# A change to a kernel

A Trainium2 kernel in raw Bass. Each change is traced through the code before it is run; then its result is given, and at the end why.

## The inputs

From the reference program:

~~~python
D_MODEL = 1024
BATCH = 1
SEQ = 256
DEPTH = 2
DEC_BATCH = 8
DEC_SEQ = 4
PAST_LEN = 2048
PAGE_SIZE = 128
N_MIXERS = 2
N_MLSTM_LAYERS = (DEPTH + 1) // 2
N_CMLP_LAYERS = DEPTH // 2
MLSTM_PROJ = 2
MLSTM_INNER = MLSTM_PROJ * D_MODEL
MLSTM_HEADS = 4
MLSTM_HEAD_DIM = MLSTM_INNER // MLSTM_HEADS
QKV_BLOCK = 4
N_QKV_BLOCKS = MLSTM_INNER // QKV_BLOCK
CONV_WIDTH = 4
MLSTM_CHUNK = 64
STAB_INIT = -1e30
CMLP_CHUNK = 128
CMLP_HIDDEN = 4 * D_MODEL
CMLP_HALF = CMLP_HIDDEN // 2
CMLP_GROUPS = 8
CMLP_GROUP_DIM = CMLP_HALF // CMLP_GROUPS
MOE_GROUPS = 4
MOE_EXPERTS_PER_GROUP = 8
MOE_TOP_GROUPS = 1
MOE_TOP_K = 2
MOE_HIDDEN = 512
kernel_name = 'mlstm_gmlp_hier_moe_decoder_step'
~~~

The reference program's inputs, by name, type and shape:

~~~text
x_prompt: float32 [1, 256, 1024]
x_sample: float32 [8, 4, 1024]
state_mlstm_C: float32 [1, 8, 4, 512, 512]
state_mlstm_n: float32 [1, 8, 4, 512]
state_mlstm_m: float32 [1, 8, 4]
state_mlstm_conv: float32 [1, 8, 3, 2048]
norm_mix: float32 [2, 1024]
norm_ffn: float32 [2, 1024]
norm_final: float32 [1024]
mlstm_w_up: float32 [1, 1024, 4096]
mlstm_conv_w: float32 [1, 4, 2048]
mlstm_conv_b: float32 [1, 2048]
mlstm_w_q: float32 [1, 512, 4, 4]
mlstm_w_k: float32 [1, 512, 4, 4]
mlstm_w_v: float32 [1, 512, 4, 4]
mlstm_w_ig: float32 [1, 6144, 4]
mlstm_b_ig: float32 [1, 4]
mlstm_w_fg: float32 [1, 6144, 4]
mlstm_b_fg: float32 [1, 4]
mlstm_skip: float32 [1, 2048]
mlstm_hn_w: float32 [1, 4, 512]
mlstm_w_down: float32 [1, 2048, 1024]
cmlp_w_in: float32 [1, 1024, 4096]
cmlp_b_in: float32 [1, 4096]
cmlp_ln_w: float32 [1, 2048]
cmlp_ln_b: float32 [1, 2048]
cmlp_w_s: float32 [1, 8, 128, 128]
cmlp_b_s: float32 [1, 8, 128]
cmlp_w_out: float32 [1, 2048, 1024]
cmlp_b_out: float32 [1, 1024]
moe_w_rg: float32 [2, 1024, 4]
moe_b_rg: float32 [2, 4]
moe_w_re: float32 [2, 4, 1024, 8]
moe_b_re: float32 [2, 4, 8]
moe_w_gate: float32 [2, 4, 8, 1024, 512]
moe_w_up: float32 [2, 4, 8, 1024, 512]
moe_w_down: float32 [2, 4, 8, 512, 1024]
~~~

## The kernel

This version passes the check below. Parts that the changes do not touch are left out, as marked.

~~~python
from contextlib import ExitStack
import concourse.bass as bass
from concourse import mybir
F32 = mybir.dt.float32
BF16 = mybir.dt.bfloat16
I32 = mybir.dt.int32
ALU = mybir.AluOpType
ACT = mybir.ActivationFunctionType
AX = mybir.AxisListType
P = 128
D = 1024
KD = D // P
NPROMPT = 256
NB = 8
SB = 4
NS = NB * SB
NT = NPROMPT + NS
TOK = [(0, 128), (128, 128), (256, NS)]
INNER = 2048
KI = INNER // P
H = 4
DH = INNER // H
MH = DH // P
XE = 3 + NPROMPT + NB * 7
XS = 3 + NPROMPT
KSCALE = DH ** -0.5
G = 4
EPG = 8
NE = G * EPG
F = 512
MF = F // P
CAP = 64
ROUNDS = -(-NT // CAP)
NSLOT = 2 * NT
SLOTS = NSLOT + CAP
CG = 8
PAGE = 4096
RING = 6
NEG = -1.0e30
ZLAG = 9
UPD = (5, 6, 7, 0)
EARLIER = 1024.0
def build(nc, A, O):
    with ExitStack() as ctx:
        def sb(name, shape, dt=F32):
            return ctx.enter_context(nc.sbuf_tensor(name, shape, dt))
        sems = {}
        def s(name):
            if name not in sems:
                sems[name] = ctx.enter_context(nc.semaphore("s_" + name))
            return sems[name]
        def at(t, off, *dims):
            n = 1
            for d in dims:
                n *= d
            v = t[:, off:off + n]
            if len(dims) == 1:
                return v
            if len(dims) == 2:
                return v.rearrange("p (a b) -> p a b", b=dims[1])
            return v.rearrange("p (a b c) -> p a b c", b=dims[1], c=dims[2])
        B = [ctx.enter_context(nc.psum_tensor(f"bank{i}", [P, 512], F32)) for i in range(8)]
        xT = sb("xT", [P, KD, NT])
        hT = sb("hT", [P, KD, NT])
        ident = sb("ident", [P, P])
        ones = sb("ones", [P, P])
        before = sb("before", [P, P])
        bmask = sb("bmask", [P, 32])
        vecs = sb("vecs", [P, 192])
        wif = sb("wif", [P, 48, 8])
        wr = sb("wr", [P, 2, KD, 36])
# ... lines 72 to 75 left out
        nT = sb("nT", [P, MH, 32])
# ... lines 77 to 98 left out
        xe = at(arena, 0, KI, XE)
# ... lines 100 to 110 left out
        raw_vec = at(arena, 15792, 2, P)
        raw_conv = at(arena, 16048, INNER)
# ... lines 113 to 115 left out
        snum = at(high, 1024, DH)
# ... lines 117 to 133 left out
        wqkv = at(high, 10048 + 576, 4, 48)
        nraw = at(high, 11200, 512)
# ... lines 136 to 164 left out
        V = {}
        vec_rows = [("norm_mix", 16), ("norm_ffn", 16), ("norm_final", 8), ("mlstm_conv_w", 64), ("mlstm_conv_b", 16),
                    ("cmlp_b_out", 8), ("mlstm_skip", 16), ("mlstm_hn_w", 16), ("cmlp_b_in", 32)]
# ... lines 168 to 171 left out
        def vec(name, k):
            return vecs[:, V[name] + k:V[name] + k + 1]
        NORM = [V["norm_mix"], V["norm_ffn"], V["norm_mix"] + 8, V["norm_ffn"] + 8, V["norm_final"]]
        place = {}
        count = [0] * RING
        for key, slots in (("up", [0, 1, 2, 0]), ("C", [(4 + p) % 3 for p in range(16)]), ("z", [2, 0, 1, 3]),
                           ("down", [4, 5, 3, 4]), ("in", [0, 1, 2, 3, 4, 5, 0, 1]), ("out", [2, 3, 4, 5])):
            for j, slot in enumerate(slots):
                count[slot] += 2 if key == "C" else 1
                place[key, j] = (slot, 16 * count[slot])
        def page(key, j):
            return ring[:, place[key, j][0], :]
        def landed(eng, key, j):
            slot, n = place[key, j]
            eng.wait_ge(s(f"page_landed{slot}"), n)
        def expert_pages(j):
            return (ring[:, 2 * j, :].rearrange("p (k f) -> p k f", k=KD),
                    ring[:, 2 * j + 1, :].rearrange("p (k f) -> p k f", k=KD),
                    ring[:, 4 + j, :].rearrange("p (k f) -> p k f", k=MF))
        def sample_view(t):
            return t[:, XS:XE].rearrange("p (b x) -> p b x", x=7)
        block = ctx.enter_context(nc.Block())
        @block.sync
        def _(sp):
            def load(key, j, src, dst=None):
                slot, _ = place[key, j]
                sp.dma_start(page(key, j) if dst is None else dst, src).then_inc(s(f"page_landed{slot}"), 16)
            w_up = A["mlstm_w_up"][0].rearrange("(k p) n -> p k n", p=P)
            w_dn = A["mlstm_w_down"][0].rearrange("(k p) n -> p k n", p=P)
            w_in = A["cmlp_w_in"][0].rearrange("(k p) n -> p k n", p=P)
            w_out = A["cmlp_w_out"][0].rearrange("(k p) n -> p k n", p=P)
            def k8(v):
                return v.rearrange("p (k n) -> p k n", k=KD)
            def k16(v):
                return v.rearrange("p (k n) -> p k n", k=KI)
            def state(t, p, n):
                h, b = p // 4, 2 * (p % 4) + n
                return t[0, b, h].rearrange("(i p) v -> p i v", p=P)
            def cview(p, n):
                return page("C", p)[:, 2048 * n:2048 * n + 2048].rearrange("p (i v) -> p i v", v=DH)
            def load_state(p):
                for n in range(2):
                    load("C", p, state(A["state_mlstm_C"], p, n), cview(p, n))
            for j, (t0, n) in enumerate(TOK):
                src = A["x_prompt"][0, t0:t0 + n, :] if j < 2 else A["x_sample"].rearrange("b s n -> (b s) n")
                sp.dma_start(xtok[0:n, j, :], src).then_inc(s("x_landed"), 16)
            def load_z(j):
                load("z", j, w_up[:, :, 2048 + 512 * j:2560 + 512 * j], k8(page("z", j)))
            for j in range(3):
                load("up", j, w_up[:, :, 512 * j:512 * j + 512], k8(page("up", j)))
            sp.wait_ge(s("xm_mm"), 4)
            load("up", 3, w_up[:, :, 1536:2048], k8(page("up", 3)))
            for p in range(2):
                sp.wait_ge(s("xm_mm"), 4 * (p + 2))
                load_state(p)
            sp.wait_ge(s("xm_mm"), 16)
            load_state(2)
            for p in range(16):
                sp.wait_ge(s("c_new"), 8 * (p + 1))
                for n in range(2):
                    sp.dma_start(state(O["C_s"], p, n), cview(p, n)).then_inc(s("c_stored"), 16)
                sp.wait_ge(s("c_stored"), 32 * (p + 1))
                if p + 3 < 16:
                    load_state(p + 3)
                else:
                    load_z(p - 13)
            sp.wait_ge(s("num_mm"), 2 * H)
            for i in range(2):
                sp.wait_ge(s(f"cp_stored{i}"), 16 * 8)
            sp.wait_ge(s("cv_stored"), 32)
            load_z(3)
            for j in range(4):
                if j == 2:
                    sp.wait_ge(s("z_mm"), 16)
# ... lines 246 to 256 left out
                def turn(it, pair):
                    (g0, u0, d0), (g1, u1, d1) = expert_pages(0), expert_pages(1)
                    for slot, (dst, src, used) in enumerate((
                            (g0, gate, "gu_mm0"), (u0, up, "gu_mm0"), (g1, gate, "gu_mm1"), (u1, up, "gu_mm1"),
                            (d0, down, "y_mm"), (d1, down, "y_mm"))):
                        j = slot // 2 if slot < 4 else slot - 4
                        if slot in before_loop:
                            sp.wait_ge(s(before_loop[slot][0]), before_loop[slot][1])
                        sp.wait_ge(s(used), it)
                        sp.dma_start(dst, src[bass.ds(L * NE + 2 * pair + j, 1)].rearrange("a p k f -> p (a k) f")) \
                            .then_inc(s(f"expert_landed{slot}"), 16)
# ... lines 268 to 302 left out
        def _(pool):
            chain = [0]
            def link(ins):
                chain[0] += 1
                ins.then_inc(s("pool_chain"), 1)
                pool.wait_ge(s("pool_chain"), chain[0])
            def keep(t, pattern, base, mult, fill=0.0, op=ALU.is_ge):
                return pool.affine_select(out=t, in_=t, compare_op=op, fill=fill, base=base,
                                          pattern=pattern, channel_multiplier=mult)
            link(pool.memset(ident[:], 0.0))
            keep(ident[:], [[-1, P]], 0, 1, 1.0, ALU.not_equal).then_inc(s("consts"), 1)
            pool.memset(ones[:], 1.0).then_inc(s("consts"), 1)
            link(pool.memset(bmask[:], 1.0))
            link(keep(bmask[:], [[-4, 32]], 0, 1))
            keep(bmask[:], [[4, 32]], 3, -1).then_inc(s("consts"), 1)
            link(pool.memset(before[:], 1.0))
            keep(before[:], [[1, P]], -1, -1).then_inc(s("consts"), 1)
            pool.memset(xe[:, :, 0:3], 0.0).then_inc(s("consts"), 1)
            link(pool.memset(small[:], 0.0))
            link(pool.memset(eps6, 1e-6))
            pool.memset(eps5, 1e-5).then_inc(s("consts"), 1)
            pool.memset(rows[:], 0.0).then_inc(s("consts"), 1)
            pool.memset(gt[0:96, 0, :], 0.0).then_inc(s("consts"), 1)
            pool.wait_ge(s("consts"), 3)
            pool.wait_ge(s("raw_out"), 7)
            for n in range(3):
                for i in range(4):
                    pool.tensor_tensor(
                        bd[:, n, :, :].rearrange("p m (n d) -> p m n d", d=4)[:, :, :, i],
                        wqkv[:, i, 16 * n:16 * n + 16].unsqueeze(2).to_broadcast([P, KI, 32]),
                        bmask[:].unsqueeze(1).to_broadcast([P, KI, 32]), ALU.mult).then_inc(s("bd"), 1)
            pool.wait_ge(s("gate_part"), KI)
            pool.wait_ge(s("bd"), 12)
            pool.memset(qz, 0.0).then_inc(s("qz_zero"), 1)
            n_in = A["state_mlstm_n"][0].rearrange("b h d -> h b d")
            n_out = O["n_s"][0].rearrange("b h d -> h b d")
            for h in range(2):
# ... lines 340 to 348 left out
            for h in range(H):
# ... lines 350 to 353 left out
                link(keep(es, [[SB, NB], [1, SB]], 0, -1))
                keep(es, [[-SB, NB], [0, SB]], 0, 1).then_inc(s("e_masked"), 1)
                pool.wait_ge(s("ns_out"), h + 1)
                pool.dma_start(n_out[h], nrow[:, h % 2, :]).then_inc(s(f"n_stored{h % 2}"), 16)
# ... lines 358 to 372 left out
                pool.memset(xsT[:, :, NSLOT:SLOTS], 0.0).then_inc(s("xs_pad"), 1)
                if L == 0:
                    pool.wait_ge(s("ws_out"), 2)
                    keep(wsT, [[0, CG], [1, P]], 0, -1).then_inc(s("ws_masked"), 1)
                    pool.wait_ge(s("v_norm"), 3)
                    pool.dma_start(O["v_s"][0].rearrange("b s n -> (b s) n"), vtk[0:NS, 2, :]).then_inc(s("v_stored"), 16)
                    pool.wait_ge(s("v_stored"), 16)
        @block.scalar
        def _(act):
            ld = [0]
            def get(dst, src):
                act.dma_start(dst, src, allow_slow_non_contiguous=True).then_inc(s("raw_landed"), 16)
            for name, n in vec_rows:
                c0 = V[name]
                half, r0 = (0, c0) if c0 < 128 else (1, c0 - 128)
                a = A[name]
                flat = a if len(a.shape) == 1 else a.rearrange({2: "a b -> (a b)", 3: "a b c -> (a b c)"}[len(a.shape)])
                act.dma_start(raw_vec[r0:r0 + n, half, :], flat.rearrange("(r p) -> r p", p=P)) \
                    .then_inc(s("vec_landed"), 16)
            for n, name in enumerate(("mlstm_w_q", "mlstm_w_k", "mlstm_w_v")):
                get(raw_qkv[16 * n:16 * n + 16], A[name][0].rearrange("(m n) c d -> m (n c d)", m=KI))
            for n, name in enumerate(("mlstm_w_ig", "mlstm_w_fg")):
                get(raw_if[0:48, n, :], A[name][0].rearrange("(t p) h -> t (p h)", p=P))
            get(raw_re[0:64], A["moe_w_re"].rearrange("i g (k p) e -> (i g k) (p e)", p=P))
            get(raw_rg[0:16], A["moe_w_rg"].rearrange("i (k p) g -> (i k) (p g)", p=P))
            get(raw_conv[0:24], A["state_mlstm_conv"][0].rearrange("b c n -> (b c) n"))
            get(nraw[0:32], A["state_mlstm_n"][0].rearrange("b h d -> (b h) d"))
            get(m0[:], A["state_mlstm_m"][0].rearrange("b h -> h b"))
            get(gb[:, 0:1], A["mlstm_b_ig"].rearrange("o h -> h o"))
            get(gb[:, 1:2], A["mlstm_b_fg"].rearrange("o h -> h o"))
            for i in range(2):
                get(rbias[:, i, 0:G], A["moe_b_rg"][i:i + 1].to_broadcast([P, G]))
                get(rbias[:, i, G:36], A["moe_b_re"][i:i + 1].rearrange("o g e -> o (g e)").to_broadcast([P, NE]))
            def square(k):
                act.activation(hT[:, k, :], xT[:, k, :], ACT.Square).then_inc(s("sq"), 1)
            def norm(n, x_sem=None, x_before=0):
                if x_sem:
                    for k in range(KD):
                        act.wait_ge(s(x_sem), x_before + k + 1)
                        square(k)
                act.wait_ge(s("ss"), n + 1)
                act.activation(stdv, B[7][:, 0:NT], ACT.Sqrt, bias=eps6, scale=1.0 / D).then_inc(s("std"), 1)
            for k in range(KD):
                act.wait_ge(s("x_tr"), k + 1)
                act.activation(xT[:, k, :], B[k % 2][:, 0:NT], ACT.Copy).then_inc(s("xT"), 1)
                act.wait_ge(s("xT"), k + 1)
                square(k)
            act.wait_ge(s("consts"), 6)
            norm(0)
            for m in range(KI + 1):
                if m < KI:
                    act.wait_ge(s("xm_mm"), m + 1)
                    act.activation(xe[:, m, 3:XS], B[m % 4][:, 0:NPROMPT], ACT.Copy).then_inc(s("xm_out"), 1)
                    act.activation(sample_view(xe[:, m, :])[:, :, 3:7],
                                   B[m % 4][:, NPROMPT:NT].rearrange("p (b s) -> p b s", s=SB),
                                   ACT.Copy).then_inc(s("xm_out"), 1)
                    act.activation(xms[:, m, :], B[m % 4][:, NPROMPT:NT], ACT.Copy).then_inc(s("xm_out"), 1)
                if m > 0:
                    c = m - 1
                    act.wait_ge(s("conv"), c + 1)
                    act.activation(xc[:, c, 0:NPROMPT], ctmp[:, c % 2, 0:NPROMPT], ACT.Silu).then_inc(s("xc"), 1)
                    act.activation(xc[:, c, NPROMPT:NT].rearrange("p (b s) -> p b s", s=SB),
                                   sample_view(ctmp[:, c % 2, :])[:, :, 0:4], ACT.Silu).then_inc(s("xc"), 1)
            for m in range(KI):
                act.wait_ge(s("qkv_mm"), m + 1)
                if m == 0:
                    act.wait_ge(s("raw_out"), 7)
                act.activation(qT[:, m, :], B[m % 2][:, 0:NT], ACT.Copy).then_inc(s("q_out"), 1)
                if m >= 2:
                    act.wait_ge(s("gate_part"), m - 1)
                act.activation(vtr[:, m % 2, :], B[4 + m % 2][:, 0:NT], ACT.Copy).then_inc(s("v_out"), 1)
            act.wait_ge(s("gate_part"), KI)
            act.wait_ge(s("consts"), 8)
            for n in range(3):
                ins = act.activation(gt[32 * n:32 * n + 8, 0, :], B[6][32 * n:32 * n + 8, 0:NT], ACT.Copy)
            ins.then_inc(s("gates_act"), 1)
            act.wait_ge(s("gates_pe"), 1)
            act.activation(gt[0:4, 1, :], B[0][0:4, 0:NT], ACT.Identity, bias=gb[:, 0:1]).then_inc(s("gates_act"), 1)
            act.activation(gt[0:4, 2, :], B[1][0:4, 0:NT], ACT.Identity, bias=gb[:, 1:2]).then_inc(s("gates_act"), 1)
            act.wait_ge(s("gates_dve"), 1)
            act.activation(gt[0:4, 4, :], gt[0:4, 3, :], ACT.Exp, scale=-1.0).then_inc(s("gates_act"), 1)
            act.wait_ge(s("gates_act"), 4)
            act.wait_ge(s("consts"), 2)
            act.activation(gt[0:4, 3, :], gt[0:4, 4, :], ACT.Ln, bias=ones[0:4, 0:1]).then_inc(s("gates_act"), 1)
            act.wait_ge(s("gates_pe"), 2)
            for j, (_, n) in enumerate(TOK):
                b = B[2][0:n, 128 * j:128 * j + 128]
                act.activation(tm[0:n, j, 0:4], b[:, 0:4], ACT.Copy).then_inc(s("tm"), 1)
                act.activation(tm[0:n, j, 4:8], b[:, 32:36], ACT.Exp, scale=-1.0).then_inc(s("tm"), 1)
                act.activation(tm[0:n, j, 8:12], b[:, 96:100], ACT.Exp).then_inc(s("tm"), 1)
            act.activation(decn[:], B[3][0:NB, 0:H], ACT.Exp).then_inc(s("tm"), 1)
            act.wait_ge(s("tm"), 10)
            cst_n = 0
            for h in range(H):
# ... lines 467 to 480 left out
                for j, (_, n) in enumerate(TOK):
                    act.activation(vtok[0:n, j, :], B[4 + j][0:n, :], ACT.Copy).then_inc(s("vtok"), 1)
                for n in range(4):
                    act.wait_ge(s("spread_mm"), 4 * h + n + 1)
                    if n < 2 and h > 0:
                        act.wait_ge(s("parts"), 4 * h)
                    elif n >= 2:
                        act.wait_ge(s("parts"), 4 * h + n - 1)
                    act.activation(y16[:, n % 2, :], B[1 + n][:, :], ACT.Copy).then_inc(s("y1"), 1)
                for i in range(MH):
                    act.wait_ge(s("cp_mm"), 4 * h + i + 1)
                    if cst_n >= 2:
                        act.wait_ge(s(f"cp_stored{i % 2}"), 16 * (cst_n // 2))
                    act.activation(cst[:, i % 2, :], B[5 + i % 2][:, :], ACT.Copy).then_inc(s("cp_out"), 1)
                    act.wait_ge(s("cp_out"), cst_n + 1)
                    act.dma_start(O["C_p"][0, 0, h, 128 * i:128 * i + 128, :], cst[:, i % 2, :]) \
                        .then_inc(s(f"cp_stored{i % 2}"), 16)
                    cst_n += 1
                act.wait_ge(s("np_mm"), h + 1)
                if h > 0:
                    act.wait_ge(s("np_stored"), 16 * h)
                act.activation(nst[:], B[0][0:1, :], ACT.Copy).then_inc(s("np_out"), 1)
                act.wait_ge(s("np_out"), h + 1)
                act.dma_start(O["n_p"][0, :, h, :], nst[:]).then_inc(s("np_stored"), 16)
                act.wait_ge(s("rden"), 2 * h + 1)
                for j in range(2):
                    act.activation(hhp[h][:, j, :], B[1 + j][:, :], ACT.Copy, scale=rden[:, j:j + 1]) \
                        .then_inc(s("hh"), 1)
                act.wait_ge(s("c_mm"), 32 * (h + 1))
                act.activation(snum, B[4][:, :], ACT.Copy).then_inc(s("snum"), 1)
                act.wait_ge(s("num_mm"), 2 * h + 2)
                act.wait_ge(s("rden"), 2 * h + 2)
                act.activation(hhs[h][0:NS], B[4][0:NS, :], ACT.Copy, scale=rden[0:NS, 2:3]).then_inc(s("hh"), 1)
            for m in range(KI):
                act.wait_ge(s("z_mm"), m + 1)
                act.activation(zs[:, m, :], B[m % 4][:, 0:NT], ACT.Silu).then_inc(s("zs"), 1)
                if m == 3:
                    act.wait_ge(s("mv"), 12)
                    act.activation(mvsd, mvsd, ACT.Sqrt, bias=eps5).then_inc(s("hsd"), 1)
            def moe(L, base):
                norm(1 + 2 * L, ("down_add", "out_add")[L])
                for n in range(6):
# ... lines 523 to 538 left out
                with act.Fori(0, rounds * 16) as i:
# ... lines 540 to 545 left out
                    for c in range(2):
                        act.activation(ysb[:, F * c:F * c + F], B[2 + c][:, :], ACT.Copy).then_inc(s("y_out"), 1)
                last = act.value_load(table[0:1, ROUNDS * NE + 2:ROUNDS * NE + 3], min_val=0, max_val=ROUNDS * 16)
                return base + rounds * 16, base + last
# ... lines 550 to 563 left out
            for n in range(6):
                j, c = divmod(n, 2)
                t = TOK[j][1]
                act.wait_ge(s("y_tr"), n + 1)
                act.activation(ytok[0:t, j, 512 * c:512 * c + 512], B[n][0:t, :], ACT.Copy).then_inc(s("y_ready"), 1)
        @block.tensor
        def _(pe):
            mm, tr = pe.matmul, pe.transpose
            def sum_squares(n, k):
                pe.wait_ge(s("sq"), KD * n + k + 1)
                ins = mm(B[7][:, 0:NT], ones[:], hT[:, k, :], start=(k == 0), stop=(k == KD - 1),
                         skip_group_check=True)
                if k == KD - 1:
                    ins.then_inc(s("ss"), 1)
            pe.wait_ge(s("consts"), 1)
            pe.wait_ge(s("x_landed"), 48)
            for k in range(KD):
                if k >= 2:
                    pe.wait_ge(s("xT"), k - 1)
                for j, (t0, n) in enumerate(TOK):
                    ins = tr(B[k % 2][:, t0:t0 + n], xtok[0:n, j, 128 * k:128 * k + 128], ident[0:n, 0:n])
                ins.then_inc(s("x_tr"), 1)
            pe.wait_ge(s("vec_landed"), 16 * len(vec_rows))
            tr(B[2][:, 0:128], raw_vec[:, 0, :], ident[:])
            tr(B[2][:, 128:192], raw_vec[0:64, 1, :], ident[0:64, 0:64]).then_inc(s("raw_tr"), 1)
            pe.wait_ge(s("consts"), 2)
            for k in range(KD):
                sum_squares(0, k)
            pe.wait_ge(s("raw_landed"), 16 * (3 + 2 + 4 + 3 + 4))
            for i in range(4):
                ins = tr(B[3][:, 48 * i:48 * i + 48], raw_qkv[0:48].rearrange("m (p d) -> m p d", d=4)[:, :, i],
                         ident[0:48, 0:48])
            ins.then_inc(s("raw_tr"), 1)
            for n in range(8):
                ins = tr(B[4][:, 48 * n:48 * n + 48],
                         raw_if[0:48, n // 4, :].rearrange("t (p h) -> t p h", h=4)[:, :, n % 4], ident[0:48, 0:48])
            ins.then_inc(s("raw_tr"), 1)
            for e in range(8):
                ins = tr(B[5][:, 64 * e:64 * e + 64], raw_re[0:64].rearrange("m (p e) -> m p e", e=8)[:, :, e],
                         ident[0:64, 0:64])
            ins.then_inc(s("raw_tr"), 1)
            for g in range(4):
                ins = tr(B[6][:, 16 * g:16 * g + 16], raw_rg[0:16].rearrange("m (p g) -> m p g", g=4)[:, :, g],
                         ident[0:16, 0:16])
            ins.then_inc(s("raw_tr"), 1)
            pe.wait_ge(s("xT"), KD)
            for m in range(KI):
                ins = tr(B[1][:, 24 * m:24 * m + 24], raw_conv[0:24, 128 * m:128 * m + 128], ident[0:24, 0:24])
            ins.then_inc(s("raw_tr"), 1)
            for i in range(MH):
                ins = tr(B[0][:, 32 * i:32 * i + 32], nraw[0:32, 128 * i:128 * i + 128], ident[0:32, 0:32])
            ins.then_inc(s("raw_tr"), 1)
            pe.wait_ge(s("raw_out"), 7)
            def dense(key, groups, per, width, kt, rhs, done, freed, first=None, after=None):
                m = 0
                for j in range(groups):
                    landed(pe, key, j)
                    w = page(key, j).rearrange("p (k n) -> p k n", k=kt)
                    for i in range(per):
                        if m >= 4:
                            freed(m - 4)
                        for k in range(kt):
                            if m == 0 and first:
                                first(k)
                            ins = mm(B[m % 4][:, 0:NT], w[:, k, 128 * i:128 * i + 128], rhs(k),
                                     start=(k == 0), stop=(k == kt - 1))
                        ins.then_inc(s(done), 1)
                        if after:
                            after(m)
                        m += 1
            def normed(n):
                return lambda k: pe.wait_ge(s("h_norm"), KD * n + k + 1)
            def squares_behind(n):
                def after(m):
                    if m > 0:
                        sum_squares(n, m - 1)
                    if m == KD - 1:
                        sum_squares(n, m)
                return after
            dense("up", 4, 4, 512, KD, lambda k: hT[:, k, :], "xm_mm", lambda m: pe.wait_ge(s("xm_out"), 3 * m + 3),
                  first=normed(0))
            def gate_part(m):
                pe.wait_ge(s("q_out"), m + 1)
                pe.wait_ge(s("k_out"), m + 1)
                pe.wait_ge(s("v_out"), m + 1)
                for n, src in enumerate((qT[:, m, :], kT[:, m, :], vtr[:, m % 2, :])):
                    ins = mm(B[6][32 * n:32 * n + 8, 0:NT], wif[:, 16 * n + m, :], src,
                             start=(m == 0), stop=(m == KI - 1), skip_group_check=True)
                ins.then_inc(s("gate_part"), 1)
            pe.wait_ge(s("bd"), 12)
            pe.wait_ge(s("xm_out"), 3 * KI)
            for m in range(KI):
                pe.wait_ge(s("xc"), 2 * m + 2)
# ... lines 657 to 702 left out
            for j, (t0, n) in enumerate(TOK):
                tr(B[2][0:n, 128 * j:128 * j + 128], rows[:, t0:t0 + n], ident[:])
            tr(B[3][0:NB, 0:H], catA[0:4, NT:NT + 8], ident[0:4, 0:4]).then_inc(s("gates_pe"), 1)
            pe.wait_ge(s("tm"), 10)
            pe.wait_ge(s("part_masks"), 1)
            for h in range(H):
                if h > 0:
                    pe.wait_ge(s("hh"), 3 * h)
                    pe.wait_ge(s("rden"), 2 * h)
                    pe.wait_ge(s("c_new"), 32 * h)
                mm(B[0][:, 0:NT + 8 + NS], ident[0:4, h:h + 1].to_broadcast([4, P]), catA[:, :],
                   start=True, stop=True).then_inc(s("bc_mm"), 1)
# ... lines 715 to 744 left out
                mm(B[3][:, 1:2], stw[:, 256:384], ones[:, 0:1], start=False, stop=True).then_inc(s("num_mm"), 1)
                mm(B[7][0:NB, :], bmask[0:NS, 0:NB], wk[0:NS, 2, :], start=True, stop=True).then_inc(s("ns_mm"), 1)
                pe.wait_ge(s("cp_out"), MH * h + MH)
                pe.wait_ge(s("qz"), 2 * h + 1)
                for b in range(NB):
# ... lines 750 to 761 left out
                    for i in range(MH):
                        n = (NB * h + b) * MH + i
                        if n >= 4:
                            pe.wait_ge(s("c_new"), n - 3)
                        mm(B[UPD[i]][:, :], wk8[g:g + 32, b // 4, 128 * i:128 * i + 128], v8[g:g + 32, b // 4, :],
                           start=True, stop=True).then_inc(s("c_mm"), 1)
                pe.wait_ge(s("rden"), 2 * h + 1)
                mm(B[3][0:NS, 2:3], stw[0:NS, 384:416], ones[0:NS, 0:1], start=True, stop=False)
                pe.wait_ge(s("qz"), 2 * h + 2)
                for i in range(MH):
                    mm(B[3][0:NS, 2:3], ew[:, 32 * i:32 * i + 32], ones[:, 0:1], start=False, stop=(i == MH - 1))
                pe.wait_ge(s("snum"), h + 1)
                mm(B[4][0:NS, :], fold, snum, start=True, stop=False)
                mm(B[4][0:NS, :], stw[0:NS, 384:416], vtok[0:NS, 2, :], start=False, stop=True) \
                    .then_inc(s("num_mm"), 1)
            pe.wait_ge(s("hh"), 3 * H)
            pe.wait_ge(s("c_new"), 32 * H)
            pe.wait_ge(s("ns_out"), H)
            def hidden(m):
                h, i = divmod(m, MH)
                pe.wait_ge(s("hn"), 3 * h + 3)
                if m >= 2:
                    pe.wait_ge(s("y_in"), m - 1)
                for j, (t0, n) in enumerate(TOK):
                    src = hhp[h][:, j, 128 * i:128 * i + 128] if j < 2 else hhs[h][0:NS, 128 * i:128 * i + 128]
                    ins = tr(B[4 + m % 2][:, t0:t0 + n], src, ident[0:n, 0:n])
                ins.then_inc(s("hn_tr"), 1)
            dense("z", 4, 4, 512, KD, lambda k: hT[:, k, :], "z_mm", lambda m: pe.wait_ge(s("zs"), m + 1),
                  after=lambda m: hidden(m - ZLAG) if m >= ZLAG else None)
            for m in range(KI - ZLAG, KI):
                hidden(m)
            dense("down", 4, 2, 256, KI, lambda k: xc[:, k, :], "down_mm", lambda m: pe.wait_ge(s("down_add"), m + 1),
                  first=lambda k: pe.wait_ge(s("y_mix"), k + 1), after=squares_behind(1))
            def moe(L, base):
                for j, (t0, t) in enumerate(TOK):
# ... lines 797 to 808 left out
                pe.wait_ge(s("router_dve"), 3 * L + 3)
                pe.wait_ge(s("consts"), 4)
                m2 = rt[:, 0:96].rearrange("p (j e) -> p j e", j=3)
                for j, (_, t) in enumerate(TOK):
# ... lines 813 to 886 left out
            def v_by_token(m):
# ... lines 888 to 895 left out
                if m in (5, 9, 13, 17):
                    pe.wait_ge(s("gelu"), 4 * c + 4)
                    for j, (t0, t) in enumerate(TOK):
# ... lines 899 to 903 left out
                        ins.then_inc(s("vtok_mm"), 1)
            dense("in", 8, 4, 512, KD, lambda k: hT[:, k, :], "in_mm", lambda m: pe.wait_ge(s("gelu"), m + 1),
                  first=normed(2), after=v_by_token)
            pe.wait_ge(s("vtk"), 12)
# ... lines 908 to 920 left out
            pe.wait_ge(s("gelu"), 2 * KI)
            dense("out", 4, 2, 256, KI, lambda k: uT[:, k, :], "out_mm", lambda m: pe.wait_ge(s("out_add"), m + 1),
                  first=lambda k: pe.wait_ge(s("mixed"), k + 1), after=squares_behind(3))
            moe(1, turns)
            for n in range(6):
# ... lines 926 to 928 left out
                    if j == 0:
                        normed(4)(4 * c + k)
                    ins = tr(B[n][0:t, 128 * k:128 * k + 128], hT[:, 4 * c + k, t0:t0 + t], ident[:])
                ins.then_inc(s("y_tr"), 1)
        @block.vector
        def _(dve):
            chain = [0]
            def link(ins):
                chain[0] += 1
                ins.then_inc(s("dve_chain"), 1)
                dve.wait_ge(s("dve_chain"), chain[0])
            tt, ts, stt, copy = dve.tensor_tensor, dve.tensor_scalar, dve.scalar_tensor_tensor, dve.tensor_copy
            raws = [
                (vecs[:], B[2][:, 0:192]),
                (wqkv, B[3][:, 0:192].rearrange("p (i m) -> p i m", i=4)),
                (wif[:].rearrange("p t n -> p n t"), B[4][:, 0:384].rearrange("p (n t) -> p n t", n=8)),
                None, None,
                (sample_view_all(xe), B[1][:, 0:384].rearrange("p (m b c) -> p m b c", m=KI, b=NB)),
                (nT[:], B[0][:, 0:128].rearrange("p (i r) -> p i r", i=MH)),
            ]
            def norm(n):
                dve.wait_ge(s("std"), n + 1)
                link(dve.reciprocal(rstd, stdv))
                for k in range(KD):
                    stt(hT[:, k, :], xT[:, k, :], vecs[:, NORM[n] + k:NORM[n] + k + 1], rstd, ALU.mult, ALU.mult) \
                        .then_inc(s("h_norm"), 1)
            for n in range(7):
                dve.wait_ge(s("raw_tr"), n + 1)
                if n == 3:
                    for i in range(2):
                        for g in range(G):
                            ins = copy(wr[:, i, :, G + EPG * g:G + EPG * g + EPG],
                                       B[5][:, :].rearrange("p (e r k) -> p r k e", e=8, r=8)[:, 4 * i + g, :, :])
                elif n == 4:
                    for i in range(2):
                        ins = copy(wr[:, i, :, 0:G],
                                   B[6][:, 0:64].rearrange("p (g i k) -> p i k g", g=4, i=2)[:, i, :, :])
                else:
                    if n == 5:
                        dve.wait_ge(s("consts"), 5)
                    ins = copy(*raws[n])
                ins.then_inc(s("raw_out"), 1)
                if n == 0:
                    dve.wait_ge(s("raw_out"), 1)
                    norm(0)
            dve.wait_ge(s("raw_out"), 7)
            dve.wait_ge(s("consts"), 6)
            dve.tensor_reduce(gfold, ident[:, 0:96].rearrange("p (g c) -> p c g", g=3)[:, 0:8, :], AX.X, ALU.add) \
                .then_inc(s("gfold"), 1)
            W = XE - 3
            for m in range(KI):
                dve.wait_ge(s("xm_out"), 3 * m + 3)
                if m >= 2:
                    dve.wait_ge(s("xc"), 2 * m - 2)
                y = ctmp[:, m % 2, 0:W]
                link(ts(y, xe[:, m, 0:W], vec("mlstm_conv_w", m), vec("mlstm_conv_b", m), ALU.mult, ALU.add))
                for i in range(1, 4):
                    ins = stt(y, xe[:, m, i:i + W], vec("mlstm_conv_w", KI * i + m), y, ALU.mult, ALU.add)
# ... lines 987 to 989 left out
            for m in range(KI):
                dve.wait_ge(s("qkv_mm"), m + 1)
                copy(kT[:, m, :], B[2 + m % 2][:, 0:NT]).then_inc(s("k_out"), 1)
            dve.wait_ge(s("xc"), 2 * KI)
            copy(cv27[:, :, 0:3], xe[:, :, NPROMPT:NPROMPT + 3]).then_inc(s("cv27"), 1)
            copy(cv27[:, :, 3:27].rearrange("p m (b c) -> p m b c", c=3), sample_view_all(xe, 4)).then_inc(s("cv27"), 1)
            for n in range(4):
                dve.wait_ge(s("cv_tr"), n + 1)
                copy(cvout[0:27, 512 * n:512 * n + 512], B[4 + n % 2][0:27, :]).then_inc(s("cv_out"), 1)
            gi, gf, tmp, lf, ones4, fs, a, ap = (gt[0:4, n, :] for n in (1, 2, 3, 4, 5, 6, 7, 8))
            radd = gt[0:4, 9, :]
# ... lines 1001 to 1018 left out
            Alast = catA[:, NPROMPT + 3:NT:SB]
            dve.wait_ge(s("consts"), 7)
            link(tt(catA[:, NT:NT + 8], m0[:], Alast, ALU.subtract))
            link(tt(catA[:, NT + 8:NT + 8 + NS].rearrange(bs, s=SB), m0[:].unsqueeze(2).to_broadcast([4, NB, SB]), Amb,
# ... lines 1023 to 1026 left out
            tt(rows[96:100, NPROMPT:NT].rearrange(bs, s=SB), gt[0:4, 7, NPROMPT:NT].rearrange(bs, s=SB),
               Alast.unsqueeze(2).to_broadcast([4, NB, SB]), ALU.subtract).then_inc(s("gates_dve"), 1)
            for half in range(2):
                copy(spread[0:NS, half, :].rearrange("p (b c s) -> p b c s", b=4, c=8),
# ... lines 1031 to 1038 left out
            link(tt(notp[:, 2:3], notp[:, 2:3], notp[:, 3:4], ALU.add))
            ts(notp, notp, -1.0, None, ALU.mult).then_inc(s("part_masks"), 1)
            dve.wait_ge(s("part_masks"), 1)
            dve.wait_ge(s("tm"), 10)
            for h in range(H):
# ... lines 1044 to 1051 left out
                for n in range(4):
# ... lines 1053 to 1058 left out
                    link(copy(y, z))
                    stt(dst[:, n % 2, :], y, f[:, 1:2], z, ALU.mult, ALU.add).then_inc(s("parts"), 1)
                    dve.wait_ge(s("parts"), 4 * h + n + 1)
                dve.wait_ge(s("bc_exp"), 2 * h + 2)
# ... lines 1063 to 1091 left out
                for b in range(NB):
                    cpage = page("C", 4 * h + b // 2).rearrange("p (c v) -> p c v", v=DH)
                    for i in range(MH):
                        c = cpage[:, MH * (b % 2) + i, :]
                        n = (NB * h + b) * MH + i
                        dve.wait_ge(s("c_mm"), n + 1)
                        stt(c, c, decb[:, h, b:b + 1], B[UPD[i]][:, :], ALU.mult, ALU.add).then_inc(s("c_new"), 1)
                dve.wait_ge(s("num_mm"), 2 * h + 2)
                link(ts(dden[0:NS, 2:3], B[3][0:NS, 2:3], -1.0, None, ALU.mult))
# ... lines 1101 to 1103 left out
            def hh(h, j):
                return hhp[h][:, j, :] if j < 2 else hhs[h][0:NS]
            dve.wait_ge(s("hh"), 3 * H)
            mean = rstd[:, 0:12]
            for h in range(H):
                for j, (_, n) in enumerate(TOK):
                    c = 3 * h + j
                    link(dve.bn_stats(lnst[0:n], hh(h, j)))
                    link(dve.bn_aggr(stdv[0:n, 2 * c:2 * c + 2], lnst[0:n]))
                    copy(mvsd[0:n, c:c + 1], stdv[0:n, 2 * c + 1:2 * c + 2]).then_inc(s("mv"), 1)
            dve.wait_ge(s("hsd"), 1)
            link(dve.reciprocal(mean, mvsd))
# ... lines 1116 to 1120 left out
            for m in range(KI):
# ... lines 1122 to 1126 left out
                else:
                    dve.wait_ge(s("y_mix"), m - 1)
                ts(t, B[4 + m % 2][:, 0:NT], vec("mlstm_hn_w", m), None, ALU.mult).then_inc(s("y_in"), 1)
                dve.wait_ge(s("y_in"), m + 1)
                link(stt(t, xc[:, m, :], vec("mlstm_skip", m), t, ALU.mult, ALU.add))
# ... lines 1132 to 1137 left out
                def v3(o, n):
                    return rt[:, o:o + 3 * n].rearrange("p (j e) -> p j e", j=3)
                def bc(t, n):
                    return t.unsqueeze(2).to_broadcast([P, 3, n])
                def bj(t, n):
                    return t.unsqueeze(1).to_broadcast([P, 3, n])
# ... lines 1144 to 1169 left out
                def first_max(out, val, vmax, idx, n):
                    link(dve.tensor_reduce(vmax, val, AX.X, ALU.max))
                    link(tt(out, val, bc(vmax, n), ALU.is_equal))
                    k = key[:, :, 0:n]
                    link(stt(k, out, -EARLIER, idx, ALU.mult, ALU.add))
                    link(dve.tensor_reduce(rmin, k, AX.X, ALU.min))
                    link(tt(out, k, bc(rmin, n), ALU.is_equal))
# ... lines 1177 to 1251 left out
                def fetch(n, j):
                    o = dve.value_load(table[0:1, bass.ds(n, 1)], min_val=0, max_val=NSLOT)
                    copy(xcx[:, j, :].rearrange("p (k c) -> p k c", k=KD), xsT[:, :, bass.ds(o, CAP)]) \
                        .then_inc(s(f"xcx{j}"), 1)
# ... lines 1256 to 1326 left out
def sample_view_all(xe, first=0):
    return xe[:, :, XS:XE].rearrange("p m (b x) -> p m b x", x=7)[:, :, :, first:first + 3]
_INS = ["x_prompt", "x_sample", "state_mlstm_C", "state_mlstm_n", "state_mlstm_m", "state_mlstm_conv",
# ... lines 1330 to 1333 left out
_OUTS = [("y_p", (1, NPROMPT, D)), ("y_s", (NB, SB, D)), ("C_p", (1, 1, H, DH, DH)), ("n_p", (1, 1, H, DH)),
         ("m_p", (1, 1, H)), ("conv_p", (1, 1, 3, INNER)), ("C_s", (1, NB, H, DH, DH)), ("n_s", (1, NB, H, DH)),
         ("m_s", (1, NB, H)), ("conv_s", (1, NB, 3, INNER)), ("v_s", (1, NB, SB, INNER))]
def kernel(**inputs):
# ... lines 1338 to 1342 left out
    arrays, ins, outs = {}, {}, {}
    for name in _INS:
        a = _np.ascontiguousarray(inputs[name])
        arrays[f"in_{name}"] = a
        ins[name] = nc.dram_tensor(f"in_{name}", a.shape, _mybir.dt.from_np(a.dtype), kind="ExternalInput").ap()
    for name, shape in _OUTS:
        outs[name] = nc.dram_tensor(f"out_{name}", shape, F32, kind="ExternalOutput").ap()
# ... lines 1350 to 1353 left out
~~~

## The check

Each version is built for the chip and then run in the instruction-level simulator with its race detector on. The run must end, and the outputs must be finite and agree with the reference within bounds. A version can fail by a data race, a semaphore race, a deadlock, NaN or inf, wrong values, a read of memory that it has not written, or a refusal by the build. The simulator fills memory that was never written with NaN and refuses most reads of bytes that still belong to an earlier tile.

## Change 1, to the kernel above

~~~diff
--- before.py
+++ after.py
@@ -188,6 +188,11 @@
             return (ring[:, 2 * j, :].rearrange("p (k f) -> p k f", k=KD),
                     ring[:, 2 * j + 1, :].rearrange("p (k f) -> p k f", k=KD),
                     ring[:, 4 + j, :].rearrange("p (k f) -> p k f", k=MF))
+        def state(t, p, n):
+            h, b = p // 4, 2 * (p % 4) + n
+            return t[0, b, h].rearrange("(i p) v -> p i v", p=P)
+        def cview(p, n):
+            return page("C", p)[:, 2048 * n:2048 * n + 2048].rearrange("p (i v) -> p i v", v=DH)
         def sample_view(t):
             return t[:, XS:XE].rearrange("p (b x) -> p b x", x=7)
         block = ctx.enter_context(nc.Block())
@@ -204,17 +209,19 @@
                 return v.rearrange("p (k n) -> p k n", k=KD)
             def k16(v):
                 return v.rearrange("p (k n) -> p k n", k=KI)
-            def state(t, p, n):
-                h, b = p // 4, 2 * (p % 4) + n
-                return t[0, b, h].rearrange("(i p) v -> p i v", p=P)
-            def cview(p, n):
-                return page("C", p)[:, 2048 * n:2048 * n + 2048].rearrange("p (i v) -> p i v", v=DH)
             def load_state(p):
                 for n in range(2):
                     load("C", p, state(A["state_mlstm_C"], p, n), cview(p, n))
             for j, (t0, n) in enumerate(TOK):
                 src = A["x_prompt"][0, t0:t0 + n, :] if j < 2 else A["x_sample"].rearrange("b s n -> (b s) n")
                 sp.dma_start(xtok[0:n, j, :], src).then_inc(s("x_landed"), 16)
+            for name, n in vec_rows:
+                c0 = V[name]
+                half, r0 = (0, c0) if c0 < 128 else (1, c0 - 128)
+                a = A[name]
+                flat = a if len(a.shape) == 1 else a.rearrange({2: "a b -> (a b)", 3: "a b c -> (a b c)"}[len(a.shape)])
+                sp.dma_start(raw_vec[r0:r0 + n, half, :], flat.rearrange("(r p) -> r p", p=P)) \
+                    .then_inc(s("vec_landed"), 16)
             def load_z(j):
                 load("z", j, w_up[:, :, 2048 + 512 * j:2560 + 512 * j], k8(page("z", j)))
             for j in range(3):
@@ -227,10 +234,7 @@
             sp.wait_ge(s("xm_mm"), 16)
             load_state(2)
             for p in range(16):
-                sp.wait_ge(s("c_new"), 8 * (p + 1))
-                for n in range(2):
-                    sp.dma_start(state(O["C_s"], p, n), cview(p, n)).then_inc(s("c_stored"), 16)
-                sp.wait_ge(s("c_stored"), 32 * (p + 1))
+                sp.wait_ge(s(f"c_stored{p % 3}"), 32 * (p // 3 + 1))
                 if p + 3 < 16:
                     load_state(p + 3)
                 else:
@@ -324,7 +328,7 @@
             pool.memset(rows[:], 0.0).then_inc(s("consts"), 1)
             pool.memset(gt[0:96, 0, :], 0.0).then_inc(s("consts"), 1)
             pool.wait_ge(s("consts"), 3)
-            pool.wait_ge(s("raw_out"), 7)
+            pool.wait_ge(s("raw_out"), 2)
             for n in range(3):
                 for i in range(4):
                     pool.tensor_tensor(
@@ -382,13 +386,6 @@
             ld = [0]
             def get(dst, src):
                 act.dma_start(dst, src, allow_slow_non_contiguous=True).then_inc(s("raw_landed"), 16)
-            for name, n in vec_rows:
-                c0 = V[name]
-                half, r0 = (0, c0) if c0 < 128 else (1, c0 - 128)
-                a = A[name]
-                flat = a if len(a.shape) == 1 else a.rearrange({2: "a b -> (a b)", 3: "a b c -> (a b c)"}[len(a.shape)])
-                act.dma_start(raw_vec[r0:r0 + n, half, :], flat.rearrange("(r p) -> r p", p=P)) \
-                    .then_inc(s("vec_landed"), 16)
             for n, name in enumerate(("mlstm_w_q", "mlstm_w_k", "mlstm_w_v")):
                 get(raw_qkv[16 * n:16 * n + 16], A[name][0].rearrange("(m n) c d -> m (n c d)", m=KI))
             for n, name in enumerate(("mlstm_w_ig", "mlstm_w_fg")):
@@ -436,7 +433,7 @@
             for m in range(KI):
                 act.wait_ge(s("qkv_mm"), m + 1)
                 if m == 0:
-                    act.wait_ge(s("raw_out"), 7)
+                    act.wait_ge(s("raw_tr"), 5)
                 act.activation(qT[:, m, :], B[m % 2][:, 0:NT], ACT.Copy).then_inc(s("q_out"), 1)
                 if m >= 2:
                     act.wait_ge(s("gate_part"), m - 1)
@@ -506,8 +503,13 @@
                 for j in range(2):
                     act.activation(hhp[h][:, j, :], B[1 + j][:, :], ACT.Copy, scale=rden[:, j:j + 1]) \
                         .then_inc(s("hh"), 1)
-                act.wait_ge(s("c_mm"), 32 * (h + 1))
-                act.activation(snum, B[4][:, :], ACT.Copy).then_inc(s("snum"), 1)
+                for p in range(4 * h, 4 * h + 4):
+                    if p % 4 == 3:
+                        act.wait_ge(s("c_mm"), 32 * (h + 1))
+                        act.activation(snum, B[4][:, :], ACT.Copy).then_inc(s("snum"), 1)
+                    act.wait_ge(s("c_new"), 8 * (p + 1))
+                    for n in range(2):
+                        act.dma_start(state(O["C_s"], p, n), cview(p, n)).then_inc(s(f"c_stored{p % 3}"), 16)
                 act.wait_ge(s("num_mm"), 2 * h + 2)
                 act.wait_ge(s("rden"), 2 * h + 2)
                 act.activation(hhs[h][0:NS], B[4][0:NS, :], ACT.Copy, scale=rden[0:NS, 2:3]).then_inc(s("hh"), 1)
@@ -597,6 +599,8 @@
             for n in range(8):
                 ins = tr(B[4][:, 48 * n:48 * n + 48],
                          raw_if[0:48, n // 4, :].rearrange("t (p h) -> t p h", h=4)[:, :, n % 4], ident[0:48, 0:48])
+            for i in range(MH):
+                ins = tr(B[4][:, 384 + 32 * i:416 + 32 * i], nraw[0:32, 128 * i:128 * i + 128], ident[0:32, 0:32])
             ins.then_inc(s("raw_tr"), 1)
             for e in range(8):
                 ins = tr(B[5][:, 64 * e:64 * e + 64], raw_re[0:64].rearrange("m (p e) -> m p e", e=8)[:, :, e],
@@ -605,15 +609,9 @@
             for g in range(4):
                 ins = tr(B[6][:, 16 * g:16 * g + 16], raw_rg[0:16].rearrange("m (p g) -> m p g", g=4)[:, :, g],
                          ident[0:16, 0:16])
+            for m in range(KI):
+                ins = tr(B[6][:, 64 + 24 * m:88 + 24 * m], raw_conv[0:24, 128 * m:128 * m + 128], ident[0:24, 0:24])
             ins.then_inc(s("raw_tr"), 1)
-            pe.wait_ge(s("xT"), KD)
-            for m in range(KI):
-                ins = tr(B[1][:, 24 * m:24 * m + 24], raw_conv[0:24, 128 * m:128 * m + 128], ident[0:24, 0:24])
-            ins.then_inc(s("raw_tr"), 1)
-            for i in range(MH):
-                ins = tr(B[0][:, 32 * i:32 * i + 32], nraw[0:32, 128 * i:128 * i + 128], ident[0:32, 0:32])
-            ins.then_inc(s("raw_tr"), 1)
-            pe.wait_ge(s("raw_out"), 7)
             def dense(key, groups, per, width, kt, rhs, done, freed, first=None, after=None):
                 m = 0
                 for j in range(groups):
@@ -641,7 +639,8 @@
                         sum_squares(n, m)
                 return after
             dense("up", 4, 4, 512, KD, lambda k: hT[:, k, :], "xm_mm", lambda m: pe.wait_ge(s("xm_out"), 3 * m + 3),
-                  first=normed(0))
+                  first=normed(0), after=lambda m: pe.wait_ge(s("raw_out"), 2) if m == 0 else None)
+            pe.wait_ge(s("raw_out"), 5)
             def gate_part(m):
                 pe.wait_ge(s("q_out"), m + 1)
                 pe.wait_ge(s("k_out"), m + 1)
@@ -938,40 +937,31 @@
                 ins.then_inc(s("dve_chain"), 1)
                 dve.wait_ge(s("dve_chain"), chain[0])
             tt, ts, stt, copy = dve.tensor_tensor, dve.tensor_scalar, dve.scalar_tensor_tensor, dve.tensor_copy
-            raws = [
-                (vecs[:], B[2][:, 0:192]),
-                (wqkv, B[3][:, 0:192].rearrange("p (i m) -> p i m", i=4)),
-                (wif[:].rearrange("p t n -> p n t"), B[4][:, 0:384].rearrange("p (n t) -> p n t", n=8)),
-                None, None,
-                (sample_view_all(xe), B[1][:, 0:384].rearrange("p (m b c) -> p m b c", m=KI, b=NB)),
-                (nT[:], B[0][:, 0:128].rearrange("p (i r) -> p i r", i=MH)),
-            ]
             def norm(n):
                 dve.wait_ge(s("std"), n + 1)
                 link(dve.reciprocal(rstd, stdv))
                 for k in range(KD):
                     stt(hT[:, k, :], xT[:, k, :], vecs[:, NORM[n] + k:NORM[n] + k + 1], rstd, ALU.mult, ALU.mult) \
                         .then_inc(s("h_norm"), 1)
-            for n in range(7):
-                dve.wait_ge(s("raw_tr"), n + 1)
-                if n == 3:
-                    for i in range(2):
-                        for g in range(G):
-                            ins = copy(wr[:, i, :, G + EPG * g:G + EPG * g + EPG],
-                                       B[5][:, :].rearrange("p (e r k) -> p r k e", e=8, r=8)[:, 4 * i + g, :, :])
-                elif n == 4:
-                    for i in range(2):
-                        ins = copy(wr[:, i, :, 0:G],
-                                   B[6][:, 0:64].rearrange("p (g i k) -> p i k g", g=4, i=2)[:, i, :, :])
-                else:
-                    if n == 5:
-                        dve.wait_ge(s("consts"), 5)
-                    ins = copy(*raws[n])
+            def raw_copies(n, copies):
+                dve.wait_ge(s("raw_tr"), n)
+                for dst, src in copies:
+                    ins = copy(dst, src)
                 ins.then_inc(s("raw_out"), 1)
-                if n == 0:
-                    dve.wait_ge(s("raw_out"), 1)
-                    norm(0)
-            dve.wait_ge(s("raw_out"), 7)
+            raw_copies(1, [(vecs[:], B[2][:, 0:192])])
+            dve.wait_ge(s("raw_out"), 1)
+            norm(0)
+            raw_copies(2, [(wqkv, B[3][:, 0:192].rearrange("p (i m) -> p i m", i=4))])
+            raw_copies(3, [(wif[:].rearrange("p t n -> p n t"), B[4][:, 0:384].rearrange("p (n t) -> p n t", n=8)),
+                           (nT[:], B[4][:, 384:512].rearrange("p (i r) -> p i r", i=MH))])
+            raw_copies(4, [(wr[:, i, :, G + EPG * g:G + EPG * g + EPG],
+                            B[5][:, :].rearrange("p (e r k) -> p r k e", e=8, r=8)[:, 4 * i + g, :, :])
+                           for i in range(2) for g in range(G)])
+            dve.wait_ge(s("consts"), 5)
+            raw_copies(5, [(wr[:, i, :, 0:G], B[6][:, 0:64].rearrange("p (g i k) -> p i k g", g=4, i=2)[:, i, :, :])
+                           for i in range(2)] +
+                       [(sample_view_all(xe), B[6][:, 64:448].rearrange("p (m b c) -> p m b c", m=KI, b=NB))])
+            dve.wait_ge(s("raw_out"), 5)
             dve.wait_ge(s("consts"), 6)
             dve.tensor_reduce(gfold, ident[:, 0:96].rearrange("p (g c) -> p c g", g=3)[:, 0:8, :], AX.X, ALU.add) \
                 .then_inc(s("gfold"), 1)
~~~

### Trace

**Step 1. The diff in order.**
- `state` and `cview` move from the sync body to `build`.
- The nine `raw_vec` loads move from the ACT queue to the SP queue, on `vec_landed`.
- The sync loop of 16 loses its `c_new` wait and its stores; it waits on `c_stored{p % 3}` at `32 * (p // 3 + 1)`.
- Pool waits `raw_out` 2, formerly 7, before writing `bd`.
- ACT loses the `raw_vec` loads; its first `qT` copy waits `raw_tr` 5.
- ACT's head loop takes the C_s stores, with the `snum` copy at `p % 4 == 3`.
- PE puts the nT transposes in B[4] columns 384:512 and the conv transposes in B[6] columns 64:448; the B[1] and B[0] groups and the waits `xT` 8 and `raw_out` 7 go.
- `dense("up")` gets an `after` waiting `raw_out` 2 at m = 0; `raw_out` 5 follows it.
- DVE's seven raw groups become five `raw_copies`.

**Step 2. New names.** `state` uses only its arguments and DH. `cview` calls `page`, which stands above it in `build`. ACT calls `state(O["C_s"], p, n)` and `cview(p, n)` with its own loop variables; `cst_n` is separate, so reusing `n` clobbers nothing. The moved vector loop uses `vec_rows`, `V`, `A`, `raw_vec`, all in `build`. Both names resolve.

**Step 3. Vector loads.** Nine DMAs of 16 give 144, and PE waits `16 * len(vec_rows)` = 144. All nine must finish, so no partial count can meet the wait. SP waits on nothing before issuing them. A plain copy is legal from SP.

**Step 4. Store counts.** Does each SP wait name exactly its page's stores? p = 0: `c_stored0` ≥ 32, two stores of 16. p = 3: `c_stored0` ≥ 64. p = 7: `c_stored1` ≥ 96, from p = 1, 4, 7. p = 13: `c_stored1` ≥ 160, from 1, 4, 7, 10, 13. p = 15: `c_stored0` ≥ 192, from 0, 3, 6, 9, 12, 15. Could page 3's increments help meet the wait of 32? ACT issues them after `c_new` 32, which needs page 3 loaded, which SP does only after that wait. The DMA skill page warns of two in-flight DMAs sharing one semaphore; here both are needed for the full total, so the count is exact.

**Step 5. Page reuse.** Page p sits in slot (4+p)%3: p = 0 slot 1, p = 3 slot 1. Loading p = 3 follows both stores of p = 0. Does dropping SP's `c_new` wait expose DVE's update or PE's reads? ACT waits `c_new` 8(p+1) before each store, and that count follows the DVE writes, which follow `c_mm`; the store's completion carries all that to SP. The z loads at p = 13, 14, 15 use slots 2, 0, 1, and C pages 13, 14, 15 sit in 2, 0, 1. PE's reads of C in the state products are partly left out, but the old order rested on the same `c_new`.

**Step 6. Deadlock through ACT.** Head 0: ACT waits `c_new` 8, stores page 0; 16, page 1; 24, page 2; then `c_mm` 32, `snum`, `c_new` 32, page 3. Page 3 needs page 0 stored: it is issued before ACT blocks on `c_mm` 32. Head 1 needs pages 4 to 7: page 4 needs page 1 stored, page 5 page 2, page 6 page 3, all issued in head 0; page 7 needs page 4, stored first in head 1. Had `snum` stayed ahead of the stores, `c_mm` 32 would have waited on page 3 for ever; its place at the fourth trip avoids that. Does `c_new` 32(h+1) need something ACT does later? The printed DVE update loop waits only for `c_mm`; PE's `num_mm` needs `snum`, done before. Head 3 ends with p = 15 at 128 = 32*4. No cycle appears.

**Step 7. Bank shapes.** B[4]: 8*48 = 384, then 4*32 = 128, ending at 512, exactly one bank. B[6]: 4*16 = 64, then 16*24 = 384, ending at 448. DVE reads `B[4][:, 384:512]` as (4, 32) and `B[6][:, 64:448]` as (16, 8, 3), the writers' order. The increment sits on the last transpose of each group; the TensorE skill page says matmuls complete in program order, so the earlier ones are covered. `raw_landed` is awaited at 16*16, which includes `raw_conv` and `nraw`. Nothing accumulates, so cleared bits do no harm.

**Step 8. The removed `xT` wait.** m = 0 writes B[0] and m = 1 B[1], which ACT read for `xT`. What orders them? `sum_squares(0, 7)` waits `sq` 8, and ACT's eighth square waits `xT` 8. PE has passed this before `dense`.

**Step 9. Banks 2 to 6 against DVE's raw reads.** m = 2 writes B[2] and m = 3 B[3]; PE waits `raw_out` 2 after m = 0, and DVE's first two groups read B[2] and B[3]. m = 0 and 1 touch neither. DVE reads B[4], B[5], B[6] while the up product uses 0 to 3. The qkv and gate products follow `pe.wait_ge(s("raw_out"), 5)`. The cycle test: DVE's second group follows `norm(0)`, which needs `ss`, already issued by PE; `raw_tr` 5 is also issued before `dense`. No cycle here.

**Step 10. Raw buffers in SBUF.** ACT can now write `xe` and `xms` before DVE ends its raw copies. If an overlay covers a raw row, is PE done reading it? `xm_mm` 1 follows all raw transposes in PE order. `qT` waits `raw_tr` 5 and also comes after `qkv_mm`. DVE's `ctmp` follows `raw_out` 5.

**Step 11. `xe` shared by two engines.** DVE's group 5 writes columns 0:3 of each seven in `XS:XE`, now concurrent with ACT's writes to 3:7 of each seven and to 3:XS. These are disjoint elements. The memset of `xe[:, :, 0:3]` precedes ACT through `consts` 6. DVE's convolution reads after its own `raw_out` 5 and `xm_out`. No byte is shared.

**Step 12. Pool's earlier `bd`.** `wqkv` is written by group 2 and Pool waits 2, so the read is fed. Does `bd` lie over `raw_if`, `raw_re`, `raw_conv` or `nraw`, which PE might still read? `raw_out` 2 proves only `raw_tr` 2. The declaration of `bd` is in lines left out, so this stays open; no printed line places it there. Later Pool work follows `gate_part` 16, itself after `raw_out` 5.

**Step 13. Leftover waits on old counts.** The printed waits for `raw_out` 7 on Pool, ACT, PE and DVE are all lowered or removed; group 5 gives five on both semaphores. `wif` and `wr` reach PE through `raw_out` 5.

**Step 14. Weighing.** No printed line yields a fault. The riskiest new access is the reload of a C page after ACT's store, closed by `sp.wait_ge(s(f"c_stored{p % 3}"), 32 * (p // 3 + 1))` together with ACT's `c_new` wait. The residual risk is an overlay of `bd`, a data race if it exists. The forecast is a pass.

Verdict before the run: it passes the check (chance of passing: 83 in 100).

### Result

The version passed the check.

## Why change 1 passed

A near version failed with a semaphore race:

~~~text
SemaphoreRace: SP (I-79) waits for semaphore $106 s_c_stored >= 32, which can be met by Activation (I-761) (incremented it to 16), Activation (I-762) (incremented it to 32) and also by Activation (I-764) (incremented it to 48), Activation (I-765) (incremented it to 64): on hardware the wait may pass after either.
~~~

From that version to this one:

~~~diff
--- before.py
+++ after.py
@@ -235,5 +235,5 @@
             load_state(2)
             for p in range(16):
-                sp.wait_ge(s("c_stored"), 32 * (p + 1))
+                sp.wait_ge(s(f"c_stored{p % 3}"), 32 * (p // 3 + 1))
                 if p + 3 < 16:
                     load_state(p + 3)
@@ -510,5 +510,5 @@
                     act.wait_ge(s("c_new"), 8 * (p + 1))
                     for n in range(2):
-                        act.dma_start(state(O["C_s"], p, n), cview(p, n)).then_inc(s("c_stored"), 16)
+                        act.dma_start(state(O["C_s"], p, n), cview(p, n)).then_inc(s(f"c_stored{p % 3}"), 16)
                 act.wait_ge(s("num_mm"), 2 * h + 2)
                 act.wait_ge(s("rden"), 2 * h + 2)
~~~

Moving the C_s stores to ACT lets several pages' stores be in flight, since ACT waits for no store to finish between them, while SP must know that one given page is stored before reloading its slot. The line that keeps this right is `sp.wait_ge(s(f"c_stored{p % 3}"), 32 * (p // 3 + 1))`, paired with `.then_inc(s(f"c_stored{p % 3}"), 16)`.

The near version differs only in those two lines. With one `c_stored`, SP's wait for 32 could be met by I-761 and I-762, or by I-764 and I-765; these are likely the stores of pages 0 and 1. The DMA skill page gives the same rule: two DMAs in flight sharing a semaphore can fill each other's count, so one semaphore per in-flight slot is needed. On a chip, SP could then reload a page still being read out; not run.

With three semaphores, pages 0, 1 and 2 count apart. Page 3 shares `c_stored0` with page 0, but SP calls `load_state(3)` only after that semaphore reaches 32, and page 3's stores wait for `c_new` 32, which needs page 3 loaded. The two stores of one page share a count that needs both.

In the earlier kernel a single `c_stored` was safe: SP issued each page's stores itself and waited `32 * (p + 1)` before the next.

The trace in hindsight. The forecast was right. Step 4 decided it: it counted 32, 64, 96, 160 and 192 and asked whether page 3's increments could help meet page 0's wait, closing that through `c_new` 32 and the reload behind the wait. Rechecked, one detail is false: step 2 says `state` uses only its arguments and DH, but it uses P (`p=P`) and not DH; P is defined at module level, so the name still resolves and the verdict is not touched. Step 6's order also holds: pages 4, 5 and 6 need pages 1, 2 and 3 stored, all issued in head 0. Step 12 rested on left-out lines, the placement of `bd`; the run settles for the simulator that no race arises there. Step 5's partly unseen PE reads of C are settled likewise. Neither is settled for a chip.

To carry over. When DMA stores move to a queue that no longer waits for each before issuing the next, check that every wait on their semaphore can be met only by the DMAs it names. Use one semaphore per slot in flight, with slot reuse held behind its wait.
